# A change to a kernel

A Trainium2 kernel in raw Bass. Each change is traced through the code before it is run; then its result is given, and at the end why.

## The inputs

From the reference program:

~~~python
D_MODEL = 1024
BATCH = 1
SEQ = 256
DEPTH = 1
RET_HEADS = 4
RET_QK_DIM = 128
RET_V_DIM = 256
RET_CHUNK = 128
RET_QK_W = RET_HEADS * RET_QK_DIM
RET_V_W = RET_HEADS * RET_V_DIM
NA_HEADS = 8
NA_HEAD_DIM = 64
NA_W = NA_HEADS * NA_HEAD_DIM
GRID_W = 64
NA_WIN_ROWS = 8
NA_WIN_COLS = 16
NA_Q_BLOCK_COLS = 16
NA_K_BLOCK_COLS = 32
NA_REL_ROWS = 2 * NA_WIN_ROWS - 1
NA_REL_COLS = 2 * NA_WIN_COLS - 1
D_FF = 2816
RMS_EPS = 1e-6
ROPE_BASE = 10000.0
NEG_INF = -1e30
MIX_SPLITS = (RET_QK_W, RET_QK_W, RET_V_W, RET_V_W, NA_W, NA_W, NA_W, D_MODEL, D_MODEL)
MIX_IN_W = sum(MIX_SPLITS)
DEPTH_2 = 2
N_MIXERS = 2
N_MOBA_LAYERS = (DEPTH_2 + 1) // 2
N_DIFF_LAYERS = DEPTH_2 // 2
MOBA_HEAD_DIM = 64
MOBA_HEADS = D_MODEL // MOBA_HEAD_DIM
MOBA_BLOCK = 256
MOBA_TOPK = 3
MOBA_Q_CHUNK = 16
DIFF_HEAD_DIM = 64
DIFF_HEADS = D_MODEL // (2 * DIFF_HEAD_DIM)
DIFF_Q_BLOCK = 128
D_FF_2 = 4 * D_MODEL
ROPE_THETA = 500000.0
MOBA_ROT = MOBA_HEAD_DIM // 4
LN_EPS = 1e-5
def setup_inputs(seed=0):
    out = dict(first_inputs(seed))
    for name, value in second_inputs(seed + 1).items():
        if name != "x":
            out[name + "_2"] = value
    return out
def setup_inputs(seed=0):
    import zlib
    import numpy as np
    out = dict(_drawn_inputs(seed))
    spreads = {}
    factors = {'na_rel_bias': 8.0,
     'ffn2_post_norm': 3.357,
     'diff_lam_q1_2': 5.783,
     'diff_lam_k1_2': 4.168,
     'diff_lam_k2_2': 3.695,
     'diff_subln_g_2': 8.0}
    for name, (base, spread) in spreads.items():
        noise = np.random.default_rng([zlib.crc32(name.encode()), seed]).standard_normal(out[name].shape)
        drawn = base * np.exp(spread * noise) if base else spread * noise
        out[name] = __import__('jax').numpy.asarray(drawn.astype(out[name].dtype))
    for name, factor in factors.items():
        out[name] = (out[name] * factor).astype(out[name].dtype)
    return out
~~~

## The kernel

This version passes the check below. Parts that the changes do not touch are left out, as marked.

~~~python
from contextlib import ExitStack
import math
import numpy as np
import concourse.bass as bass
from concourse import mybir
ALU = mybir.AluOpType
ACT = mybir.ActivationFunctionType
AX = mybir.AxisListType
F32 = mybir.dt.float32
F32R = mybir.dt.float32r
U32 = mybir.dt.uint32
I32 = mybir.dt.int32
P = 128
SEQ = 256
NT = SEQ // P
D = 1024
KD = D // P
BANK = 512
# ... lines 19 to 120 left out
        self.n += 1
    def wait(self, eng):
        eng.wait_ge(self.sem, self.n)
def two_blocks_kernel(nc, d, out):
    with ExitStack() as ctx:
        def sb(name, shape, dt=F32):
            return ctx.enter_context(nc.sbuf_tensor(name, shape, dt))
        def sem(name):
            return ctx.enter_context(nc.semaphore(name))
        def at(name, shape, offset):
            return nc.alloc_sbuf_tensor_at(name, shape, F32R, offset=offset)
        w_base = (nc.sbuf_base + 31) // 32 * 32
        w_raw = sb("w_raw", [P, RING, UNIT])
        lo_w = at("lo_w", [P, RING, UNIT], w_base)
        hi_w = sb("hi_w", [P, RING, UNIT], F32R)
        x = sb("x", [P, NT, D])
        xT_both = sb("xT", [P, KD, 2, SEQ], F32R)
        xT_hi, xT_lo = xT_both[:, :, 0, :], xT_both[:, :, 1, :]
        hT_hi = sb("hT_hi", [P, 4, SEQ], F32R)
        hT_lo = sb("hT_lo", [P, 4, SEQ], F32R)
        aux = sb("aux", [P, 4096])
        piece_acc = sb("piece_acc", [P, 2, BANK])
        piece_sums = sb("piece_sums", [P, 16 * N_PIECE])
        area_base = (nc.sbuf_base + 31) // 32 * 32
        area = sb("area", [P, 13824])
        hT2_hi = at("hT2_hi", [P, 4, SEQ], area_base + 4 * 8192)
        hT2_lo = at("hT2_lo", [P, 4, SEQ], area_base + 4 * 9216)
        ident = sb("ident", [P, P])
        quad = sb("quad", [P, P])
        table_in = sb("table_in", [P, 8])
        ln_eps = sb("ln_eps", [P, 1])
        root = sb("root", [P, NT])
        half_var = sb("half_var", [P, NT])
        vec_cols = sb("vec_cols", [P, 96])
        adab_cols = sb("adab_cols", [P, 96])
        mod_cols = sb("mod_cols", [P, 96])
        c_act = sb("c_act", [P, KD])
        aff_a = sb("aff_a", [P, 4, KD])
        aff_b = sb("aff_b", [P, 4, KD])
        decay = sb("decay", [P, 2 * RET_H])
        dk = sb("dk", [P, 6, 2 * RET_H])
        lam = sb("lam", [P, 4])
        subln = sb("subln", [P, P])
        na_mask = sb("na_mask", [P, GRID])
        sq = sb("sq", [P, NT, 2])
        rstd = sb("rstd", [P, NT])
        sq_x = sb("sq_x", [P, NT])
        rstd_x = sb("rstd_x", [P, NT])
        newton = sb("newton", [P, 4, 4 * NT])
        moments = sb("moments", [P, NT, 2])
        head_sq = sb("head_sq", [P, 4, NT])
        head_rstd = sb("head_rstd", [P, 4 * NT])
        head_eps = sb("head_eps", [P, 4, NT])
        head_root = sb("head_root", [P, 2, 2 * NT])
        shift = sb("shift", [P, NT])
        top = sb("top", [P, 2, 2, NT])
        total = sb("total", [P, 4, 4])
        inv = sb("inv", [P, 4])
        bst = sb("bst", [P, NT, 2, 6])
        last = sb("last", [P, 8])
        rel_dram = nc.dram_tensor("rel_scratch", (REL_USED * NA_H, GRID * P), F32, kind="Internal").ap()
        head_dram = nc.dram_tensor("head_scratch", (10, 32, 32, P), F32, kind="Internal").ap()
        mod_dram = nc.dram_tensor("mod_scratch", (96, P), F32, kind="Internal").ap()
        ps = ctx.enter_context(nc.psum_tensor("ps", [P, 8 * BANK], F32))
        def bank(b, n=1):
            return ps[:, b * BANK:(b + n) * BANK]
        def part(off, n, t=None):
            v = area[:, off:off + n]
            return v if t is None else v.rearrange("p (t n) -> p t n", t=t)
        act_s = part(0, NT * MLP_B, NT)
        hid = part(1024, NT * MLP_B, NT)
        zt = part(2048, NT * D, NT)
# ... lines 193 to 199 stand in the diff
        nv = part(6144, 1024, NT)
        y_nat = part(7168, 2048, NT)
        silu_rg = [part(0, 1024, NT), part(1024, 1024, NT)]
        stage = [part(7168, 1024, NT), part(8192, 1024, NT)]
        bias = [part(10240, 512, NT), part(10752, 512, NT)]
        scr = [part(11264 + 512 * i, 512) for i in range(5)]
        ret_probs, decays = scr[0:2], scr[2:4]
        decay_tmp = scr[4]
        na_scores, na_probs, na_probsT = scr[0], scr[1:3], scr[3:5]
        late_queries, late_turned = [part(0, 1024), part(1024, 1024)], [part(8192, 1024), part(3072, 1024)]
        q2T = [v.rearrange("p (t c n) -> p c t n", c=4, t=NT) for v in late_queries]
        moba_k2T = [part(2048, 1024, 4), part(3072, 1024, 4)]
        diff_k2T = [aux[:, 3072:4096].rearrange("p (c n) -> p c n", c=4), moba_k2T[1]]
        v2 = part(4096, 2048, NT)
        stage2 = [part(6144, 1024, NT), part(7168, 1024, NT)]
        o2 = part(8192, 2048, NT)
        probs = [part(10240, 768), part(11008, 768)]
        moba_probsT = part(11776, 768)
        probs_w, diff_probsT = part(11776, 384), part(12160, 384)
        rope2_t = [part(12544 + 128 * i, 128, NT) for i in range(4)]
        causal = part(13056, 3 * P)
        rot2 = part(13440, 4 * 8 * ROT).rearrange("p (c t n) -> p c t n", c=2, t=NT)
        vec_rows, later_rows, adab_rows = area[0:32, 0:P], area[0:64, 4608:4608 + P], area[0:96, 4608 + P:4608 + 2 * P]
        rel = area[0:REL_USED * NA_H, 11264 - P:11264]
        mod_rows = piece_acc[0:96, 0, 0:P]
        row_a, row_g, row_b = (aux[:, i * D:(i + 1) * D] for i in range(3))
        ffn_hT = [(hT_hi, hT_lo, 0), (hT_hi, hT_lo, 2), (hT2_hi, hT2_lo, 0)]
        mlp_hT = [(hT_hi, hT_lo, 0), (hT2_hi, hT2_lo, 0)]
        turned_hT = [(hT_hi, hT_lo, 0), (hT_hi, hT_lo, 2), (hT2_hi, hT2_lo, 0), (hT2_hi, hT2_lo, 2)]
        turned_lo, turned_sum, turned_sq = part(0, 512, 2), part(512, 512, 2), part(1024, 512, 2)
        relu_t = [aux[:, 1024 + 512 * i:1536 + 512 * i] for i in range(2)]
        rot1 = aux[:, 2048:2304].rearrange("p (c t n) -> p c t n", c=2, t=NT)
        rope1_t = [aux[:, 2304 + 256 * i:2560 + 256 * i] for i in range(4)]
        row_ffn = part(12288, D)
        lam_in, lam_prod = part(4096, 4 * HD, 4), part(4096 + 4 * HD, HD)
        ada_mlp = part(4096, 2 * UNIT)
        squares_of = aux[:, 3584:4096].rearrange("p (t n) -> p t n", t=NT)
        quarter_f32 = [aux[:, 3072:3584], aux[:, 3584:4096]]
        sq_dump = part(0, 4 * BANK, 4)
        head_squares = piece_acc[:, 1, :].rearrange("p (t n) -> p t n", t=NT)
        w_landed = [sem(f"w_landed{i}") for i in range(RING)]
        w_hi, w_lo, w_used = sem("w_hi"), sem("w_lo"), sem("w_used")
        act_done, hid_done = sem("act_done"), sem("hid_done")
        hidT, hidT_hi, hidT_lo = sem("hidT"), sem("hidT_hi"), sem("hidT_lo")
        up_low, up_sum, up_sq = sem("up_low"), sem("up_sum"), sem("up_squared")
        turned_hi_done, turned_lo_done = sem("turned_hi"), sem("turned_lo")
        part_done = sem("part_done")
        sq_done = sem("sq_done")
        shift_done = sem("shift_done")
        x_quarter, z_quarter = sem("x_quarter"), sem("z_quarter")
        xT_done, xT_out, xT_lo_done = sem("xT_done"), sem("xT_out"), sem("xT_lo_done")
        var_done, root_done = sem("var_done"), sem("root_done")
        xT_pair, xT_lo_pair = sem("xT_pair"), sem("xT_lo_pair")
        z_half, xT_half = sem("z_half"), sem("xT_half")
        third_part_taken = sem("third_part_taken")
        xT_hi_pair, xT_hi_done = sem("xT_hi_pair"), sem("xT_hi_done")
        norm_in, norm_root = sem("norm_in"), sem("norm_root")
        chunksT = sem("chunksT")
        ch_act, ch_lo = sem("ch_act"), sem("ch_lo")
        x_new = sem("x_new")
        xsq_done, rstd_x_done = sem("xsq_done"), sem("rstd_x_done")
        proj_out = sem("proj_out")
        rot_done, headT, headT_out = sem("rot_done"), sem("headT"), sem("headT_out")
        head_turned, head_saved, head_landed = sem("head_turned"), sem("head_saved"), sem("head_landed")
        late_saved, late_landed = sem("late_saved"), sem("late_landed")
        mod_landed = [sem("mod_landed0"), sem("mod_landed1")]
        mod_step = sem("mod_step")
        piece_done, mod_sums = sem("piece_done"), sem("mod_sums")
        vec_step, pool_step = sem("vec_step"), sem("pool_step")
        ld_ident, ld_x = sem("ld_ident"), [[sem(f"ld_x{t}{h}") for h in range(2)] for t in range(NT)]
        table_zero, still_zero = sem("table_zero"), sem("still_zero")
        first_landed, first_hi, first_lo = sem("first_landed"), sem("first_hi"), sem("first_lo")
# ... lines 272 to 442 left out
        def _(pe):
# ... lines 444 to 778 left out
            def ret_scores(h):
                pe.wait_ge(head_landed, 2 * 16)
# ... lines 781 to 799 left out
            def na_scores_of(pair):
                pe.wait_ge(head_landed, 4 * 16)
# ... lines 802 to 1007 left out
        def _(act):
# ... lines 1009 to 1227 left out
                cols = slice(k * BANK, (k + 1) * BANK)
                act.activation(hi_w[:, 1, cols], w_raw[:, 1, cols], ACT.Copy).then_inc(first_hi, 1)
            act.activation(hi_w[:, 1, UNIT // 2:UNIT], w_raw[:, 1, UNIT // 2:UNIT], ACT.Copy).then_inc(w_hi, 1)
            split_hi(2)
            for t in range(NT):
                x_squares(-1, t)
            for u in range(3, AHEAD):
                split_hi(u)
            act.wait_ge(vec_out, 2)
            act.activation(c_act[:, :], vec_cols[:, C_C:C_C + KD], ACT.Silu).then_inc(c_done, 1)
            swiglu(U_FFN1, B_FFN1, 1, small_vectors)
            after_rms(S_FFN1, U_MIX, vec_cols[:, C_MIX:C_MIX + KD])
            def mix_out(b):
                name, j = MIX_BLOCKS[b]
                act.wait_ge(w_used, U_MIX + 2 * b + 2)
                if b == 0:
                    act.wait_ge(rstd_x_done, 2)
                if b in (2, 3):
                    act.wait_ge(head_turned, b - 1)
                if name == "rg" and j == 0:
                    act.wait_ge(ret_s, RET_H)
                if name == "gr":
                    act.wait_ge(gated, 2)
                if name == "gn":
                    act.wait_ge(ret_y, RET_H)
                func = {"rg": ACT.Silu, "gr": ACT.Sigmoid, "gn": ACT.Sigmoid}.get(name, ACT.Copy)
                col = slice(j * BANK, (j + 1) * BANK)
                for t in range(NT):
                    dst = {"rq": stage[0][:, t, :], "rk": stage[1][:, t, :], "nq": stage[0][:, t, :],
                           "nk": stage[1][:, t, :], "rv": v_nat[:, t, col], "nv": nv[:, t, :],
                           "rg": silu_rg[j][:, t, :], "gr": g_ret[:, t, col], "gn": g_na[:, t, col]}[name]
                    ins = act.activation(dst, bank(4 + 2 * (b % 2) + t), func, scale=rstd_x[:, t:t + 1])
                ins.then_inc(proj_out, 1)
            u = U_MIX
            for slot in range(2 * N_MIX):
                if slot % 2 == 0 and slot >= 2:
                    mix_out(slot // 2 - 1)
                if 0 <= slot - 17 < NA_H:
                    h = slot - 17
                    act.wait_ge(at_t, h + 1)
                    if h >= 2:
                        act.wait_ge(at_o, 2 * (h // 2))
                    act.activation(na_probsT[h % 2], bank(2), ACT.Copy).then_inc(at_p, 1)
                if 0 <= slot - 11 < RET_H:
                    h = slot - 11
                    act.wait_ge(ret_y, h + 1)
                    act.wait_ge(ret_sq, h)
                    if h >= 2:
                        act.wait_ge(ret_out, h - 1)
                    for t in range(NT):
                        off = (2 + h % 2) * BANK + t * RET_DV
                        ins = act.activation(squares_of[:, t, :], ps[:, off:off + RET_DV], ACT.Square,
                                             accum_out=head_sq[:, h % 2, t:t + 1])
                    ins.then_inc(ret_sq, 1)
                if slot in (5, 6, 10, 11):
                    h = (5, 6, 10, 11).index(slot)
                    act.wait_ge(exponent_done, h + 1)
                    act.activation(decays[h % 2], decays[h % 2], ACT.Exp).then_inc(decay_done, 1)
                if 0 <= slot - 15 < NA_H:
                    h = slot - 15
                    act.wait_ge(at_m, h + 1)
                    if h >= 2:
                        act.wait_ge(at_t, h - 1)
                    for t in range(NT):
                        ins = act.activation(na_probs[h % 2][:, t * SEQ:(t + 1) * SEQ], na_scores[:, t * SEQ:(t + 1) * SEQ],
                                             ACT.Exp, scale=-1.0, bias=top[:, 0, 0, t:t + 1],
                                             accum_out=total[:, h % 2, t:t + 1])
                    ins.then_inc(at_e, 1)
                if 0 <= slot - 19 < NA_H and slot % 2 == 1:
                    pair = (slot - 19) // 2
                    act.wait_ge(at_o, 2 * pair + 2)
                    act.activation(hT_hi[:, pair, :], ps[:, 3 * BANK:3 * BANK + SEQ], ACT.Copy).then_inc(ch_act, 1)
                split_hi(u + slot + AHEAD)
            mix_out(N_MIX - 1)
            for j in range(2):
# ... lines 1303 to 1309 stand in the diff
                split_hi(u + slot + AHEAD)
            chunk_his(CH_MERGED, 4, lambda k: 6 * BANK + k * SEQ, hT_hi, 0)
            for slot in range(2 * N_MIX + 5, 2 * N_MIX + 7):
                split_hi(u + slot + AHEAD)
            chunk_his(CH_MERGED + 4, 4, lambda k: k * SEQ, xT_hi, 4)
            split_hi(U_FFN2 + 1)
            after_rms(S_MIX, U_FFN2, vec_cols[:, C_F2:C_F2 + KD])
            swiglu(U_FFN2, B_FFN2, 3)
            after_rms(S_FFN2, U_MOBA, aff_a[:, 0, :], aff_b[:, 0, :])
            def attention(u0, pb, hb, ab, ch_o, diff):
                k2T = diff_k2T if diff else moba_k2T
                def project_out(b):
                    name, j = QKV_BLOCKS[b]
                    n = 2 * j + (name == "k")
                    act.wait_ge(w_used, u0 + 2 * b + 2)
                    if n == 2 and name == "q":
                        act.wait_ge(head_turned, 6 + hb // 2 + 1)
                    if n == 3 and name == "k":
                        act.wait_ge(headT, hb // 2 + 1)
                    for t in range(NT):
                        dst = v2[:, t, j * BANK:(j + 1) * BANK] if name == "v" else stage2[n % 2][:, t, :]
                        ins = act.activation(dst, bank(4 + 2 * (b % 2) + t), ACT.Copy)
                    ins.then_inc(proj_out, 1)
                def weights_out(c):
                    act.wait_ge(at_t, ab + c + 1)
                    act.wait_ge(at_o, ab + c)
                    n = 3 * P if diff else 6 * P
                    dst = diff_probsT if diff else moba_probsT
                    act.activation(dst[:, 0:n], ps[:, 2 * BANK:2 * BANK + n], ACT.Copy).then_inc(at_p, 1)
                def exps(c):
                    act.wait_ge(at_m, ab + c + 1)
                    if diff and c >= 4:
                        act.wait_ge(at_w, c - 3)
                    elif not diff and c >= 4:
                        act.wait_ge(at_shares, c - 3)
                    for e in range(2):
                        for t, cols in enumerate([slice(0, P), slice(P, 3 * P)]):
                            pr = probs[c % 2][:, e * 3 * P:(e + 1) * 3 * P][:, cols]
                            ins = act.activation(pr, pr, ACT.Exp, scale=-1.0, bias=top[:, c % 2, e, t:t + 1],
                                                 accum_out=total[:, c % 4, 2 * e + t:2 * e + t + 1])
                    ins.then_inc(at_e, 1)
                def squares(c):
                    act.wait_ge(at_o, ab + c + 1)
                    act.wait_ge(at_sq, c)
                    act.wait_ge(at_out, c)
                    for t in range(NT):
                        off = 3 * BANK + SEQ + t * P
                        ins = act.activation(head_squares[:, t, 0:P], ps[:, off:off + P], ACT.Square,
                                             accum_out=head_sq[:, c % 4, t:t + 1])
                    ins.then_inc(at_sq, 1)
                def modulation_rows(n):
                    act.wait_ge(mod_T, n + 1)
                    rows, off = (32, 3 * BANK + SEQ) if n else (64, 3 * BANK)
                    act.activation(mod_rows[0:rows, :], ps[0:rows, off:off + P], ACT.Copy).then_inc(mod_row, 1)
                def norm_root_of(n):
                    act.wait_ge(norm_in, n + 1)
                    act.activation(head_root[:, n, :], head_sq[:, 2 * n:2 * n + 2, :].rearrange("p c t -> p (c t)"),
                                   ACT.Sqrt, scale=1.0 / P).then_inc(norm_root, 1)
                def pair_his(n):
                    base = PAIR_BANK[n] * BANK
                    chunk_his(ch_o + 2 * n, 2, lambda k: base + k * SEQ, xT_hi, 2 * n)
                def output_hi(c):
                    act.wait_ge(at_o, ab + c + 1)
                    act.activation((hT_hi if c < 4 else xT_hi)[:, c, :], ps[:, 3 * BANK + SEQ:4 * BANK], ACT.Copy)\
                       .then_inc(ch_act, 1)
                def last_heads_out():
                    act.wait_ge(headT, hb // 2 + 2)
                    act.wait_ge(headT_out, hb // 2 + 1)
                    act.wait_ge(late_saved, 64 * (hb // 2 + 2))
                    act.activation(k2T[1], bank(0, 2).rearrange("p (c n) -> p c n", c=4), ACT.Copy).then_inc(headT_out, 1)
                taken = squares if diff else output_hi
                before = []
# ... lines 1382 to 1465 left out
        def _(vec):
# ... lines 1467 to 1750 left out
            def swiglu(u0, b0, first, p0, n_pieces, between=None, sums=None):
# ... lines 1752 to 1767 left out
                for i in range(N_FF - 2):
# ... lines 1769 to 1771 left out
                    if piece is not None and i > 0:
                        piece_half(piece, 0, aux)
                    hidden_lo(b, i, 2, ffn_hT[i % 3])
                    if piece is not None and i == 0:
                        piece_half(piece, 0, aux)
                    if piece is not None:
                        piece_half(piece, 1, aux)
# ... lines 1779 to 1960 left out
            for slot in range(2 * N_MIX):
# ... lines 1962 to 1972 left out
                    then(vec.scalar_tensor_tensor(out=na_scores, in0=bank(h % 2), scalar=-NA_D ** -0.5,
                                                  in1=bias[h % 2].rearrange("p t n -> p (t n)"),
                                                  op0=ALU.mult, op1=ALU.subtract))
                    vec.tensor_reduce(top[:, 0, 0, :], na_scores.rearrange("p (t n) -> p t n", t=NT), AX.X, ALU.min)\
                       .then_inc(at_m, 1)
                if 0 <= slot - 16 < NA_H:
                    h = slot - 16
                    vec.wait_ge(at_e, h + 1)
                    vec.wait_ge(na_shares, h)
                    then(vec.reciprocal(inv[:, 0:NT], total[:, h % 2, 0:NT]))
                    both = na_probs[h % 2].rearrange("p (t n) -> p t n", t=NT)
                    vec.tensor_tensor(both, both, inv[:, 0:NT].unsqueeze(2).broadcast_to([P, NT, SEQ]), ALU.mult)\
                       .then_inc(na_shares, 1)
                if slot == 4:
                    later_vectors()
                if slot in (2, 4):
                    n = slot // 2 - 1
                    vec.wait_ge(proj_out, PB_MIX + n + 1)
                    if n == 1:
                        vec.wait_ge(rot_done, 1)
                    for t in range(NT):
                        rows = stage[n][:, t, :].rearrange("p (h c n) -> p h c n", h=RET_H, c=2)
                        a, b = rows[:, :, 0, :], rows[:, :, 1, :]
                        cos, sin = (rot1[:, i, t, :].unsqueeze(1).broadcast_to([P, RET_H, 64]) for i in range(2))
                        tm = [rope1_t[i].rearrange("p (h n) -> p h n", h=RET_H) for i in range(4)]
                        vec.tensor_tensor(tm[0], a, cos, ALU.mult)
                        vec.tensor_tensor(tm[1], b, sin, ALU.mult)
                        vec.tensor_tensor(tm[2], a, sin, ALU.mult)
                        then(vec.tensor_tensor(tm[3], b, cos, ALU.mult))
                        vec.tensor_tensor(a, tm[0], tm[1], ALU.subtract)
                        ins = vec.tensor_tensor(b, tm[2], tm[3], ALU.add)
                        if t == 0:
                            then(ins)
                    ins.then_inc(rot_done, 1)
                if slot in (2, 4, 6, 8):
                    n = slot // 2 - 1
                    vec.wait_ge(proj_out, PB_MIX + n + 1)
                    if n < 2:
                        vec.wait_ge(rot_done, n + 1)
                    if n >= 1:
                        vec.wait_ge(head_saved, 64 * n)
                    vec.transpose(turned, stage[n % 2].rearrange("p t n -> p (t n)")).then_inc(head_turned, 1)
                if 0 <= slot - 9 < RET_H:
                    h = slot - 9
                    vec.wait_ge(ret_s, h + 1)
                    vec.wait_ge(decay_done, h + 1)
                    if h >= 2:
                        vec.wait_ge(ret_y, h - 1)
                    vec.scalar_tensor_tensor(out=ret_probs[h % 2], in0=bank(h % 2), scalar=RET_DK ** -0.5,
                                             in1=decays[h % 2], op0=ALU.mult, op1=ALU.mult).then_inc(ret_p, 1)
                if slot in (5, 6, 10, 11):
                    h = (5, 6, 10, 11).index(slot)
                    if h >= 2:
                        vec.wait_ge(ret_p, h - 1)
                    then(vec.tensor_scalar(decay_tmp, relu_t[0], decay[:, h:h + 1], None, ALU.mult))
                    vec.scalar_tensor_tensor(out=decays[h % 2], in0=relu_t[1], scalar=decay[:, RET_H + h:RET_H + h + 1],
                                             in1=decay_tmp, op0=ALU.mult, op1=ALU.add).then_inc(exponent_done, 1)
                if 0 <= slot - 11 < RET_H:
                    h = slot - 11
                    vec.wait_ge(ret_sq, h + 1)
                    rsqrt(head_rstd[:, 0:NT], head_sq[:, h % 2, :], NT, 1.0 / RET_DV, RMS_EPS)
                    for t in range(NT):
                        off = (2 + h % 2) * BANK + t * RET_DV
                        ins = vec.tensor_scalar(y_nat[:, t, h * RET_DV:(h + 1) * RET_DV], ps[:, off:off + RET_DV],
                                                head_rstd[:, t:t + 1], None, ALU.mult)
                    ins.then_inc(ret_out, 1)
                if slot in (16, 18):
                    j = slot // 2 - 8
                    vec.wait_ge(proj_out, PB_MIX + 8 + j)
                    vec.wait_ge(ret_out, RET_H)
                    col = slice(j * BANK, (j + 1) * BANK)
                    vec.tensor_tensor(y_nat[:, :, col], y_nat[:, :, col], silu_rg[j], ALU.mult).then_inc(gated, 1)
# ... lines 2045 to 2052 stand in the diff
                    vec.wait_ge(ch_act, CH_NA + pair + 1)
                    vec.tensor_tensor(hT_lo[:, pair, :], ps[:, 3 * BANK:3 * BANK + SEQ], hT_hi[:, pair, :].bitcast(F32),
                                      ALU.subtract).then_inc(ch_lo, 1)
                split_lo(U_MIX + slot + AHEAD)
            def both(first):
                return bank(first, 2).rearrange("p (t n) -> p t n", t=NT)
            u = U_MIX + 2 * N_MIX
            cols = [slice(0, BANK), slice(BANK, 2 * BANK)]
# ... lines 2061 to 2067 stand in the diff
            split_lo(u + AHEAD)
            for n in range(2):
                vec.wait_ge(w_used, u + n + 1)
                vec.wait_ge(proj_out, PB_MIX + N_MIX)
                vec.tensor_tensor(g_na[:, :, cols[n]], g_na[:, :, cols[n]], both(6 - 2 * n), ALU.mult)\
                   .then_inc(half_merged, 1)
                split_lo(u + n + 1 + AHEAD)
            split_lo(u + 3 + AHEAD)
            def merge(n):
                vec.wait_ge(w_used, u + 4 + 2 * n)
                vec.wait_ge(half_merged, n + 1)
                then(vec.tensor_tensor(g_ret[:, :, cols[n]], g_ret[:, :, cols[n]], both(2 * n), ALU.mult))
                vec.tensor_tensor(g_ret[:, :, cols[n]], g_ret[:, :, cols[n]], g_na[:, :, cols[n]], ALU.add)\
                   .then_inc(merged, 1)
            merge(0)
            split_lo(u + 4 + AHEAD)
            chunk_los(CH_MERGED, 4, lambda k: 6 * BANK + k * SEQ, hT_hi, hT_lo, 0)
            split_lo(u + 5 + AHEAD)
            merge(1)
            split_lo(u + 6 + AHEAD)
            chunk_los(CH_MERGED + 4, 4, lambda k: k * SEQ, xT_hi, xT_lo, 4)
            split_lo(u + 7 + AHEAD)
            after_rms(S_MIX, U_FFN2, row_a, 1.0)
            swiglu(U_FFN2, B_FFN2, 0, PIECES[0], PIECES[1], sums=first_modulation)
            after_rms(S_FFN2, U_MOBA, row_ffn, 0.5)
            def attention(u0, pb, hb, ab, ch_o, diff):
                k2T = diff_k2T if diff else moba_k2T
                def rotate(n):
                    buf = stage2[n % 2]
                    vec.wait_ge(proj_out, pb + 3 * (n // 2) + n % 2 + 1)
                    if n == 0:
                        vec.wait_ge(ld_tab, 16 * 5)
                    vec.wait_ge(rot_done, hb + 2 + n)
                    rows = buf.rearrange("p t (h n) -> p t h n", n=HD)
                    a, b = rows[:, :, :, 0:ROT], rows[:, :, :, ROT:2 * ROT]
                    cos, sin = (rot2[:, i, :, :].rearrange("p t (h n) -> p t h n", n=ROT) for i in range(2))
                    tm = [r.rearrange("p t (h n) -> p t h n", n=ROT) for r in rope2_t]
                    vec.tensor_tensor(tm[0], a, cos, ALU.mult)
                    vec.tensor_tensor(tm[1], b, sin, ALU.mult)
                    vec.tensor_tensor(tm[2], a, sin, ALU.mult)
                    then(vec.tensor_tensor(tm[3], b, cos, ALU.mult))
                    vec.tensor_tensor(a, tm[0], tm[1], ALU.subtract)
                    vec.tensor_tensor(b, tm[2], tm[3], ALU.add).then_inc(rot_done, 1)
                    if n in (0, 2):
                        vec.wait_ge(rot_done, hb + 2 + n + 1)
                        vec.transpose(late_turned[n // 2], buf.rearrange("p t n -> p (t n)")).then_inc(head_turned, 1)
                def heads_out(n):
                    if n in (0, 2):
                        return
                    vec.wait_ge(headT, hb // 2 + n // 2 + 1)
                    vec.tensor_copy(k2T[n // 2], bank(0, 2).rearrange("p (c n) -> p c n", c=4)).then_inc(headT_out, 1)
                def scores(c):
                    vec.wait_ge(at_s, ab + c + 1)
                    if c >= 1:
                        vec.wait_ge(at_e, ab + c - 1)
                    if diff and c >= 2:
                        vec.wait_ge(at_w, c - 1)
                    elif not diff and c >= 2:
                        vec.wait_ge(at_t, ab + c - 1)
                    for e in range(2):
                        for t, cols in enumerate([slice(0, P), slice(P, 3 * P)]):
                            ins = vec.tensor_tensor_reduce(
                                out=probs[c % 2][:, e * 3 * P:(e + 1) * 3 * P][:, cols], in0=bank(e)[:, cols],
                                in1=causal[:, cols], scale=-HD ** -0.5, scalar=3.0e38, op0=ALU.add, op1=ALU.min,
                                accum_out=top[:, c % 2, e, t:t + 1])
                    ins.then_inc(at_m, 1)
                def combine(c):
                    vec.wait_ge(at_e, ab + c + 1)
                    vec.wait_ge(at_t, ab + c)
                    first, second = total[:, c % 4, 0:NT], total[:, c % 4, NT:2 * NT]
                    vec.scalar_tensor_tensor(out=head_eps[:, c % 4, :], in0=first, scalar=P * SUBLN_EPS, in1=first,
                                             op0=ALU.mult, op1=ALU.mult)
# ... lines 2140 to 2280 left out
                    outputs(6)
                    split_lo(u0 + 17)
                    outputs(7)
            attention(U_MOBA, PB_MOBA, 0, NA_H, CH_MOBA_O, False)
            after_ln(S_MOBA, U_MLP1)
            mlp(U_MLP1, B_MLP1, T_MLP1, S_MOBA, PIECES[0] + PIECES[1])
            after_ln(S_MLP1, U_DIFF)
            attention(U_DIFF, PB_DIFF, 4, NA_H + 8, CH_DIFF_O, True)
            after_ln(S_DIFF, U_MLP2)
            mlp(U_MLP2, B_MLP2, T_MLP2, S_DIFF)
            finish()
        @block.gpsimd
        def _(pool):
            def vector(dst, src):
                pool.dma_start(dst, src).then_inc(ld_vec2, 16)
            pool.memset(rel[:, :], 0.0).then_inc(rel_zero, 1)
            pool.wait_ge(first_landed, 32)
            for col, name in ((C_MIX, "mix_pre_norm"), (C_F2, "ffn2_pre_norm"), (C_C, "c_2")):
                pool.dma_start(vec_rows[col:col + KD, :], d[name].rearrange("o (k p) -> (o k) p", p=P)).then_inc(ld_vec, 16)
            def const(dst, src):
                pool.dma_start(dst, src).then_inc(ld_const, 16)
            def row(dst, src):
                pool.dma_start(dst, src.to_broadcast([P, D])).then_inc(ld_row, 16)
            ada = [d["ada_w_2"][layer].rearrange("(k p) n -> p k n", p=P) for layer in range(2)]
            def modulation(p0, n, buf):
                for p in range(p0, p0 + n):
                    layer, i = p // (N_PIECE // 2), p % (N_PIECE // 2)
                    for half in range(2):
                        if p >= 1:
                            pool.wait_ge(mod_step, KD * (p - 1) + 4 * half + 4)
                        dst = buf[:, half * UNIT:(half + 1) * UNIT].rearrange("p (k n) -> p k n", k=4)
                        pool.dma_start(dst, ada[layer][:, 4 * half:4 * half + 4, i * BANK:(i + 1) * BANK])\
                            .then_inc(mod_landed[half], 16)
            pool.wait_ge(w_lo, AHEAD)
            const(decay[:, 0:RET_H], d["ret_decay_fwd"].to_broadcast([P, RET_H]))
            const(decay[:, RET_H:2 * RET_H], d["ret_decay_bwd"].to_broadcast([P, RET_H]))
            for i, name in enumerate(("diff_lam_q1_2", "diff_lam_k1_2", "diff_lam_q2_2", "diff_lam_k2_2")):
                const(lam_in[:, i, :], d[name].to_broadcast([P, HD]))
            const(subln[:, :], d["diff_subln_g_2"].to_broadcast([P, P]))
            const(na_mask[:, :], d["na_mask"])
            const(quad[:, :], d["quad"])
            vector(later_rows[0:32, :], d["ln_g_2"].rearrange("l j (k p) -> (l j k) p", p=P))
            vector(later_rows[32:64, :], d["ln_b_2"].rearrange("l j (k p) -> (l j k) p", p=P))
            vector(adab_rows[:, :], d["ada_b_2"].rearrange("l (k p) -> (l k) p", p=P))
            pool.wait_ge(w_lo, RING + 1)
            modulation(0, 4, aux)
            row(row_ffn, d["ffn1_post_norm"])
            modulation(4, PIECES[0] - 4, aux)
            pool.wait_ge(rel_zero, 1)
            pad = GRID - 1 - REL_C // 2
            for h in range(NA_H):
                pool.dma_start(rel[h * REL_USED:(h + 1) * REL_USED, pad:pad + REL_C],
                               d["na_rel_bias"][0, h, 8 - GRID_R:7 + GRID_R, :]).then_inc(rel_in, 16)
            pool.wait_ge(rel_in, 16 * NA_H)
            pool.dma_start(rel_dram.rearrange("r (q c) -> r q c", c=P),
                           rel.unsqueeze(1).broadcast_to([REL_USED * NA_H, GRID, P])).then_inc(rel_out, 16)
            pool.wait_ge(rel_out, 16)
            def bias_of(h):
                if h >= 2:
                    pool.wait_ge(at_m, h - 1)
                if h >= 1:
                    pool.wait_ge(bias_in, 64 * h)
                for r in range(GRID_R):
                    src = bass.AP(tensor=rel_dram.tensor, offset=(h * REL_USED + GRID_R - 1 - r) * GRID * P + GRID - 1,
                                  ap=[[P - 1, GRID], [GRID * P, GRID_R], [1, GRID]])
                    rows = slice((r % 2) * GRID, (r % 2 + 1) * GRID)
                    dst = bias[h % 2][rows, r // 2, :].rearrange("p (k c) -> p k c", c=GRID)
                    pool.dma_start(dst, src).then_inc(bias_in, 16)
            def heads_saved(n, src):
                pool.wait_ge(head_turned, n + 1)
                for a in range(4):
                    rows = slice(32 * a, 32 * a + 32)
# ... lines 2353 to 2363 stand in the diff
            for i in range(2):
                pool.dma_start(relu_t[i], d["relu_t"][i]).then_inc(ld_tab, 16)
            pool.dma_start(rot1.rearrange("p c t n -> p (c t n)"), d["rot1"]).then_inc(ld_tab, 16)
            for h in range(2):
                bias_of(h)
            for n in range(4):
# ... lines 2370 to 2379 stand in the diff
            modulation(PIECES[0], PIECES[1], aux)
            pool.wait_ge(x_quarter, quarter(S_FFN2, 1, 1))
            pool.dma_start(causal, d["causal"]).then_inc(ld_tab, 16)
            pool.dma_start(rot2.rearrange("p c t n -> p (c t n)"), d["rot2"]).then_inc(ld_tab, 16)
            pool.wait_ge(mod_row, 1)
            pool.dma_start(mod_dram[0:64, :], mod_rows[0:64, :]).then_inc(mod_st, 16)
            pool.wait_ge(mod_st, 16)
            for n, s in enumerate((S_MOBA, S_MLP1, S_DIFF, S_MLP2)):
                layer, j = n // 2, n % 2
                r0 = 48 * layer + 24 * j + 16
                row(row_a, mod_dram[r0:r0 + KD, :].rearrange("k p -> (k p)").unsqueeze(0))
                row(row_g, d["ln_g_2"][layer, j:j + 1, :])
                row(row_b, d["ln_b_2"][layer, j:j + 1, :])
                if s == S_MLP2:
                    continue
                if s == S_MOBA:
                    pool.wait_ge(z_quarter, 1)
                    modulation(PIECES[0] + PIECES[1], PIECES[2], ada_mlp)
                pool.wait_ge(x_new, NT * (n + 1))
                if s == S_MLP1:
                    pool.wait_ge(mod_row, 2)
                    pool.dma_start(mod_dram[64:96, :], mod_rows[0:32, :]).then_inc(mod_st, 16)
                    pool.wait_ge(mod_st, 32)
            z = zt[:, 0, half_cols(1)]
            pool.wait_ge(ld_row, 16 * 3 * (S_MLP2 - S_MOBA + 2))
            pool.wait_ge(side_normed, 1)
            pool.tensor_tensor(z, z, row_g[:, half_cols(1)], ALU.mult).then_inc(side_gated, 1)
            pool.wait_ge(side_gated, 1)
            pool.tensor_tensor(x[:, 0, half_cols(1)], z, row_b[:, half_cols(1)], ALU.add).then_inc(side_fin, 1)
def _tables():
    tok = np.arange(SEQ)
    tables = {"ident": np.eye(P, dtype=np.float32), "quad": np.tile(np.eye(32, dtype=np.float32), (4, 4))}
    qc = np.arange(P) % GRID
    start = np.clip(qc - 8, 0, GRID - 16)
    kc = np.arange(GRID)
    inside = (kc[None, :] >= start[:, None]) & (kc[None, :] < start[:, None] + 16)
    tables["na_mask"] = np.where(inside, 0.0, NEG).astype(np.float32)
    tri = np.where(np.arange(P)[None, :] <= np.arange(P)[:, None], 0.0, NEG).astype(np.float32)
    tables["causal"] = np.concatenate([tri, np.zeros_like(tri), tri], axis=1)
    dist = np.stack([tok[None, :] - (np.arange(P)[:, None] + P * m) for m in range(NT)], axis=1).reshape(P, NT * SEQ)
    tables["relu_t"] = np.stack([np.maximum(dist, 0), np.maximum(-dist, 0)]).astype(np.float32)
    def rotary(inv):
        ang = tok.astype(np.float32)[:, None] * inv[None, :]
        cs = np.stack([np.cos(ang), np.sin(ang)]).astype(np.float32)
        return cs.reshape(2, NT, P, -1).transpose(2, 0, 1, 3)
    lin = np.linspace(0.0, 1.0, RET_DK // 2, dtype=np.float32)
    tables["rot1"] = rotary((1.0 / (np.float32(10000.0) ** lin)).astype(np.float32)).reshape(P, -1)
    inv2 = np.float32(500000.0) ** (-np.arange(0, 2 * ROT, 2, dtype=np.float32) / np.float32(2 * ROT))
    r2 = rotary(inv2.astype(np.float32))
    tables["rot2"] = np.tile(r2[:, :, :, None, :], (1, 1, 1, 8, 1)).reshape(P, -1)
    return {k: np.ascontiguousarray(v) for k, v in tables.items()}
def kernel(**inputs):
    import concourse.bacc as bacc
    from concourse.bass_utils import run_bass_kernel_spmd as run
    nc = bacc.Bacc("TRN2", target_bir_lowering=False, num_devices=1)
    arrays, aps = {}, {}
    for name, value in {**inputs, **_tables()}.items():
        a = np.ascontiguousarray(value)
        arrays[f"in_{name}"] = a
        aps[name] = nc.dram_tensor(f"in_{name}", a.shape, mybir.dt.from_np(a.dtype), kind="ExternalInput").ap()
    out = nc.dram_tensor("out_0", (1, SEQ, D), F32, kind="ExternalOutput").ap()
    two_blocks_kernel(nc, aps, out)
    return run(nc, [arrays], core_ids=[0]).results[0]["out_0"]
~~~

## The check

Each version is built for the chip and then run in the instruction-level simulator with its race detector on. The run must end, and the outputs must be finite and agree with the reference within bounds. A version can fail by a data race, a semaphore race, a deadlock, NaN or inf, wrong values, a read of memory that it has not written, or a refusal by the build. The simulator fills memory that was never written with NaN and refuses most reads of bytes that still belong to an earlier tile.

## Change 1, to the kernel above

~~~diff
--- before.py
+++ after.py
@@ -193,7 +193,7 @@
         mix_heads = [part(off, 1024) for off in (0, 1024, 4096, 5120)]
         qT, kT, nqT, nkT = [v.rearrange("p (t c n) -> p c t n", c=4, t=NT) for v in mix_heads]
         turned = part(9216, 1024)
-        y_landed = [aux[:, 1024 + 1024 * j:2048 + 1024 * j] for j in range(2)]
+        y_rows = [aux[:, 1024 + 1024 * j:2048 + 1024 * j] for j in range(2)]
         g_ret = part(0, 2048, NT)
         v_nat = part(2048, 2048, NT)
         g_na = v_nat
@@ -1303,7 +1303,7 @@
                 act.wait_ge(head_landed, 16 * (4 + j + 1))
                 for t in range(NT):
                     dst = xT_hi[:, 4 * j:4 * j + 4, tile(t)]
-                    src = y_landed[j].rearrange("p (t c n) -> p t c n", c=4, t=NT)[:, t]
+                    src = y_rows[j].rearrange("p (t c n) -> p t c n", c=4, t=NT)[:, t]
                     ins = act.activation(dst, src, ACT.Copy)
                 ins.then_inc(ch_act, 4)
             for slot in range(2 * N_MIX, 2 * N_MIX + 5):
@@ -2045,8 +2045,7 @@
                 if slot in (17, 19):
                     j = slot // 2 - 8
                     vec.wait_ge(gated, j + 1)
-                    vec.wait_ge(head_saved, 64 * (4 + j))
-                    vec.transpose(turned.rearrange("p (t n) -> p t n", t=NT), y_nat[:, :, j * BANK:(j + 1) * BANK])\
+                    vec.transpose(y_rows[j].rearrange("p (t n) -> p t n", t=NT), y_nat[:, :, j * BANK:(j + 1) * BANK])\
                        .then_inc(head_turned, 1)
                 if 0 <= slot - 19 < NA_H and slot % 2 == 1:
                     pair = (slot - 19) // 2
@@ -2061,7 +2060,7 @@
             for j in range(2):
                 vec.wait_ge(ch_act, CH_RET + 4 * j + 4)
                 for t in range(NT):
-                    src = y_landed[j].rearrange("p (t c n) -> p t c n", c=4, t=NT)[:, t]
+                    src = y_rows[j].rearrange("p (t c n) -> p t c n", c=4, t=NT)[:, t]
                     hi, lo = (x_part[:, 4 * j:4 * j + 4, tile(t)] for x_part in (xT_hi, xT_lo))
                     ins = vec.tensor_tensor(lo, src, hi.bitcast(F32), ALU.subtract)
                 ins.then_inc(ch_lo, 4)
@@ -2353,11 +2352,11 @@
                     pool.dma_start(head_dram[n].rearrange("y i k -> i y k")[:, :, rows],
                                    src[rows, :].rearrange("p (y j) -> p y j", j=32)).then_inc(head_saved, 16)
             def heads_loaded(n, dst):
-                pool.wait_ge(head_saved, 64 * (n + 1))
                 pool.dma_start(dst.rearrange("p (x n) -> p x n", n=P),
                                head_dram[n].rearrange("(x b) i n -> (b i) x n", b=4)).then_inc(head_landed, 16)
             def heads_exchanged(n, src, dst):
                 heads_saved(n, src)
+                pool.wait_ge(head_saved, 64 * (n + 1))
                 heads_loaded(n, dst)
             pool.wait_ge(mod_step, KD * PIECES[0])
             row(row_a, d["mix_post_norm"])
@@ -2370,10 +2369,11 @@
                 heads_exchanged(n, turned, mix_heads[n])
             for h in range(2, NA_H):
                 bias_of(h)
-                if h in (4, 6):
-                    heads_saved(2 + h // 2, turned)
-                if h in (5, 7):
-                    heads_loaded(1 + (h + 1) // 2, y_landed[(h - 5) // 2])
+            for j in range(2):
+                heads_saved(4 + j, y_rows[j])
+            pool.wait_ge(head_saved, 64 * 6)
+            for j in range(2):
+                heads_loaded(4 + j, y_rows[j])
             pool.wait_ge(x_quarter, quarter(S_MIX, 1, 1))
             row(row_ffn, d["ffn2_post_norm"])
             pool.wait_ge(xT_lo_done, quarter(S_FFN2, 1, 1))
~~~

### Trace

1. The diff, hunk by hunk.
   - `y_landed` becomes `y_rows`: the same bytes, aux columns 1024:2048 and 2048:3072.
   - The act copies after the slot loop read `y_rows[j]`, still behind `head_landed` >= 16 * (4 + j + 1).
   - The vec transposes at slots 17 and 19 write `y_rows[j]` instead of `turned`, and the wait `head_saved` >= 64 * (4 + j) is gone.
   - The vec subtraction uses the new name.
   - The `head_saved` wait moves from `heads_loaded` to `heads_exchanged`.
   - The pool saves and loads 4 and 5 move behind the whole bias loop: save 4, save 5, wait 384, load 4, load 5.

2. Name and shape. `y_rows[j].rearrange("p (t n) -> p t n", t=NT)` is [128, 2, 512] F32 in SBUF. The source `y_nat[:, :, j * BANK:(j + 1) * BANK]` is [128, 2, 512]. The old destination had that shape too. Both tensors are SBUF and start at partition 0. The operand is legal.

3. What lay in those aux bytes? `relu_t` fills 1024:2048, `rot1` 2048:2304, and `rope1_t` 2304:3328. The last printed reads of `relu_t` are vec instructions at slots 5, 6, 10 and 11. `rot1` and `rope1_t` are used by vec at slots 2 and 4. The new writers are vec at slots 17 and 19. The Trainium skill page on VectorE gives a strict FIFO with a pipeline drain between operations. The dangerous same-engine case it names is a read after a write; here a write follows reads, and Vector's own waits for `decay_done`, which Activation raises behind `exponent_done`, cover those reads. The `relu_t` and `rot1` DMAs had to land before those reads. `squares_of` begins at 3584 and `row_a` ends at 1024, so neither overlaps. No stale table is read and nothing is overwritten early in the printed lines.

4. The removed vec waits. At slot 17 `head_saved` >= 256 protected `turned` from being rewritten while save 3 read it. Nobody writes `turned` at slot 17 now. The next printed users of part 9216:10240 are `o2` in the attention blocks, far behind the pool's own wait of 256 in `heads_exchanged(3, ...)`. At slot 19 the wait of 320 protected save 4, and j=1 now has its own buffer. This suspicion closes on the separate destinations.

5. Head exchanges 0 to 3. `heads_saved(n, src)` issues four DMAs, +64. The pool then waits for 64 * (n + 1) and issues the load. For n=0 the wait is 64, for n=2 it is 192, for n=3 it is 256. This is the same order as before the hunk, so the four exchanges are unchanged.

6. Saves 4 and 5. `heads_saved(4, ...)` waits for `head_turned` >= 5. The transposes at slots 2, 4, 6 and 8 give 4, slot 17 gives 5, and slot 19 gives 6. Save 5 waits for 6. The eight save DMAs add 128 to 256, and the pool waits for 384, the full total. No printed wait uses 320 any longer. Intermixing of the two saves on `head_saved` is harmless. Before load 4 writes `y_rows[0]`, its save has finished reading it.

7. Deadlock. The pool runs `bias_of(2)` to `bias_of(7)` first. `bias_of(7)` waits for `at_m` >= 6 and `bias_in` >= 448. The printed vec slots 17 and 19 no longer wait for the pool's save 4 or 5. Act waits for loads 4 and 5 only after the slot loop. The pool can therefore reach the saves while vec finishes its slots. No cycle appears.

8. The later reuse of aux. `modulation(PIECES[0], PIECES[1], aux)` stands behind `xT_lo_done` at `quarter(S_FFN2, 1, 1)`, after the mixer merges have finished with `y_rows`. This closes.

9. Now the loads. Is each wait on `head_landed` met by one set of increments only? The new lines are `for j in range(2): heads_loaded(4 + j, y_rows[j])`, and `heads_loaded` now contains no wait. Load 4 and load 5 are issued back to back, each with `.then_inc(head_landed, 16)`. The value was 64. Act at j=0 waits for 80 and reads `y_rows[0]`; at j=1 it waits for 96. The Trainium skill page on DMA says that a DMA's engines post +1 each and finish independently, and that with two DMAs in flight on one semaphore the later one's early completions can fill the earlier one's count. So 80 can be reached with, say, 14 increments of load 4 and 2 of load 5. Two engines' share of `y_rows[0]` is then still unlanded.

10. Did the old code hold the loads apart? It issued load 4 at h=5, then `heads_saved(5, turned)` at h=6, and load 5 only after `head_saved` >= 384. Save 5's increments are issued behind load 4 on the same pool queue. The Trainium skill page on DMA describes the increment as a strongly ordered write, landing after every earlier write of that engine, and a 128-partition shape takes all 16 engines. The wait of 384 therefore implied that load 4 had landed and counted before load 5 was issued. The first four loads are separated in the same way by the save of the next n, for example 192 between loads 1 and 2.

11. Does anything replace that separation? In the new order both saves precede both loads, and the wait of 384 precedes load 4. Between load 4 and load 5 there is no instruction. Act's wait of 80 comes from another engine and does not hold the pool. The buffers differ, so load 5 destroys no data, but the count is ambiguous. Elsewhere the kernel keeps such streams apart: `mod_landed` has one semaphore per half, and `bias_of` waits for `bias_in` 64 * h before the next head.

12. Weighing. Addresses, the transposes, the saves and the progress of the engines hold. The fault is the wait for 80 on `head_landed`, which increments of either load can meet. It is a semaphore race first, with a possible early read of `y_rows[0]` as its consequence. The remaining doubt is whether the simulator treats same-queue loads as completing in order. The forecast is a semaphore race.

Verdict before the run: it fails with a semaphore race (chance of passing: 27 in 100).

### Result

The version failed with a semaphore race.

~~~text
SemaphoreRace: Activation (I-7281) waits for semaphore $150 head_landed >= 80, which can be met by Pool (I-11013) (incremented it to 80) and also by Pool (I-11014) (incremented it to 96): on hardware the wait may pass after either.
~~~

## Trying a fix

Steps 9 to 11 found this fault. I-7281 is the Activation wait for 80 at j=0; I-11013 is load 4, raising the count to 80, and I-11014 is load 5, raising it to 96. Load 5 must be issued after load 4's full count.

~~~diff
--- before.py
+++ after.py
@@ -2374,4 +2374,5 @@
             pool.wait_ge(head_saved, 64 * 6)
             for j in range(2):
+                pool.wait_ge(head_landed, 16 * (4 + j))
                 heads_loaded(4 + j, y_rows[j])
             pool.wait_ge(x_quarter, quarter(S_MIX, 1, 1))
~~~

The pool waits for 64 before load 4 and for 80 before load 5, so load 5's increments follow those that Activation's wait for 80 counts. Both values come from loads already issued, so no cycle arises, and no memory is added. The remaining risk is a second fault hidden behind the first, most likely in left-out uses of aux or `head_saved`; the printed lines show none. Chance of passing: 90 in 100.

The patched version passed the check.

The pass confirms that load 4's full count before load 5 is issued closes the race; the patched version was not run on a chip. It cures the fault and gives up the overlap of the two loads. "Load 5 must be issued after load 4's full count" is too strong: a semaphore of its own for load 5 would also do.

## Why change 1 failed

An intermediate count identifies one DMA only if no later increment can join it. By the Trainium skill page on DMA, a later DMA's engines can fill an earlier one's count. Before the change, save 5 and the wait for its full count stood between the two loads; that this is what satisfied the checker is likely, since no message says it. By that page the race is real on a chip too: Activation could copy `y_rows[0]` into `xT_hi` before load 4 has fully landed (not run).

The trace in hindsight. The forecast before the change's run was right, by the true cause; steps 9 and 11 decided it and hold. Step 10 explained the old separation, but its "a 128-partition shape takes all 16 engines" does not describe the save: each of its four DMAs covers `slice(32 * a, 32 * a + 32)`, 32 rows. Sixteen divides 32, and the skill page has all 16 engines post on SWDGE, so the conclusion stands.

Step 8's "after the mixer merges have finished with `y_rows`" names the wrong readers: the last printed ones are the Activation copies and Vector subtractions before the merges. It also rests on left-out `quarter` and `xT_lo_done` lines.

Step 4 names `o2` as the next user of area columns 9216:10240, but `hT2_lo` is allocated at `area_base + 4 * 9216`, on those same columns, and the second `swiglu` gets it through `ffn_hT` before the attention blocks. Its conclusion stands, because that follows Activation's waits for loads 4 and 5, which the pool issues only after its wait of 256.

Step 3 credits the strict FIFO to the page on VectorE; it is stated on the pages on TensorE and PSUM. The message settles step 12's doubt: being on one queue does not order the two loads' increments for the checker. The patched version's pass shows no second fault behind the first.

To carry over. When DMAs that share a semaphore are regrouped so that they run back to back, check each intermediate wait: unless something makes the first complete before the second is issued, only the combined total identifies what has landed.
